# A change to a kernel

A Trainium2 kernel in raw Bass. Each change is traced through the code before it is run; then its result is given, and at the end why.

## The inputs

From the reference program:

~~~python
D_MODEL = 1024
BATCH = 1
SEQ = 512
DEPTH = 1
CHUNK = 64
PLE_DIM = 256
SG_BLOCK = 128
SG_GROUPS = 4
SG_WIDTH = 512
SG_GROUP_CH = SG_WIDTH // SG_GROUPS
SB_HEADS = 8
SB_HEAD_DIM = 64
SB_WIDTH = SB_HEADS * SB_HEAD_DIM
SB_QBLOCK = 128
IN_SIZES = (SG_WIDTH, SG_WIDTH, SB_WIDTH, SB_WIDTH, SB_WIDTH, D_MODEL, D_MODEL)
IN_PROJ_WIDTH = 2 * SG_WIDTH + 3 * SB_WIDTH + 2 * D_MODEL
IN_SPLITS = (SG_WIDTH, 2 * SG_WIDTH, 2 * SG_WIDTH + SB_WIDTH, 2 * SG_WIDTH + 2 * SB_WIDTH,
             2 * SG_WIDTH + 3 * SB_WIDTH, 2 * SG_WIDTH + 3 * SB_WIDTH + D_MODEL)
N_EXPERTS = 64
N_GROUPS = 8
TOPK_GROUPS = 4
TOP_K = 8
EXPERT_FF = 256
SHARED_FF = 256
ROUTED_SCALE = 2.5
MOE_BLOCK = 128
LN_EPS = 1e-5
DEEPNORM_ALPHA = (2.0 * DEPTH) ** 0.25
DEEPNORM_BETA = (8.0 * DEPTH) ** -0.25
kernel_name = "hybrid_sgmlp_stickbreak_moe_deepnorm"
_drawn_inputs = setup_inputs
def setup_inputs(seed: int = 0) -> dict:
    key = jax.random.key(seed)
    ks = jax.random.split(key, 26)
    L = DEPTH
    D = D_MODEL
    def nrm(k, shape, scale):
        return jax.random.normal(k, shape, jnp.float32) * scale
    return {
        "x": nrm(ks[0], (BATCH, SEQ, D), 1.0),
        "p": nrm(ks[1], (DEPTH, BATCH, SEQ, PLE_DIM), 1.0),
        "ln_in_g": 1.0 + nrm(ks[2], (D,), 0.02),
        "ln_in_b": nrm(ks[3], (D,), 0.02),
        "w_in": nrm(ks[4], (L, D, IN_PROJ_WIDTH), D ** -0.5),
        "sg_ln_g": 1.0 + nrm(ks[5], (L, SG_WIDTH), 0.02),
        "sg_ln_b": nrm(ks[6], (L, SG_WIDTH), 0.02),
        "sg_w_s": nrm(ks[7], (L, SG_GROUPS, SG_BLOCK, SG_BLOCK), SG_BLOCK ** -0.5),
        "sg_b_s": 1.0 + nrm(ks[8], (L, SG_GROUPS, SG_BLOCK), 0.1),
        "w_branch_a": nrm(ks[9], (L, SG_WIDTH, D), SG_WIDTH ** -0.5),
        "w_branch_b": nrm(ks[10], (L, SB_WIDTH, D), SB_WIDTH ** -0.5),
        "w_out": nrm(ks[11], (L, D, D), D ** -0.5 * DEEPNORM_BETA),
        "ln1_g": 1.0 + nrm(ks[12], (L, D), 0.02),
        "ln1_b": nrm(ks[13], (L, D), 0.02),
        "router_w": nrm(ks[14], (L, D, N_EXPERTS), D ** -0.5),
        "router_bias": nrm(ks[15], (L, N_EXPERTS), 0.01),
        "moe_w_gate": nrm(ks[16], (L, N_EXPERTS, D, EXPERT_FF), D ** -0.5),
        "moe_w_up": nrm(ks[17], (L, N_EXPERTS, D, EXPERT_FF), D ** -0.5),
        "moe_w_down": nrm(ks[18], (L, N_EXPERTS, EXPERT_FF, D), EXPERT_FF ** -0.5 * DEEPNORM_BETA),
        "sh_w_gate": nrm(ks[19], (L, D, SHARED_FF), D ** -0.5),
        "sh_w_up": nrm(ks[20], (L, D, SHARED_FF), D ** -0.5),
        "sh_w_down": nrm(ks[21], (L, SHARED_FF, D), SHARED_FF ** -0.5 * DEEPNORM_BETA),
        "ple_w_proj": nrm(ks[22], (L, PLE_DIM, D), PLE_DIM ** -0.5 * DEEPNORM_BETA),
        "ple_w_gate": nrm(ks[23], (L, D, D), D ** -0.5),
        "ln2_g": 1.0 + nrm(ks[24], (L, D), 0.02),
        "ln2_b": nrm(ks[25], (L, D), 0.02),
    }
def setup_inputs(seed=0):
    import zlib
    import numpy as np
    out = dict(_drawn_inputs(seed))
    spreads = {}
    factors = {'sg_ln_g': 3.49, 'sg_ln_b': 3.434, 'ln2_g': 2.854, 'ln2_b': 2.807}
    for name, (base, spread) in spreads.items():
        noise = np.random.default_rng([zlib.crc32(name.encode()), seed]).standard_normal(out[name].shape)
        drawn = base * np.exp(spread * noise) if base else spread * noise
        out[name] = __import__('jax').numpy.asarray(drawn.astype(out[name].dtype))
    for name, factor in factors.items():
        out[name] = (out[name] * factor).astype(out[name].dtype)
    return out
~~~

## The kernel

This version passes the check below. Parts that the changes do not touch are left out, as marked.

~~~python
from contextlib import ExitStack
from dataclasses import dataclass
import concourse.bass as bass
from concourse import mybir
P = 128
D = 1024
SEQ = 512
NT = SEQ // P
KD = D // P
SG = 512
SGG = 4
HEADS = 8
# ... lines 13 to 15 left out
FF = 256
# ... lines 17 to 21 left out
FAR = 4096.0
HC = 2048
NSPLIT = 4
NRAW = 2
DENSE_PIECES = 26
# ... lines 27 to 33 left out
AX = mybir.AxisListType.X
# ... lines 35 to 43 left out
class Memory:
    def __init__(self, nc, base, cap):
        def at(name, shape, dtype, kib):
            return nc.alloc_sbuf_tensor_at(name, shape, dtype, offset=base + int(kib * KB))
# ... lines 48 to 83 left out
        self.nmr = at("nmr", [P, NT, 1], F32, 205.75)
        self.eps = at("eps", [P, 1], F32, 206.125)
# ... lines 86 to 94 stand in the diff
        self.r_bias = at("r_bias", [P, NE], F32, 190)
        self.score = at("score", [P, NT, NE], F32, 190.25)
        self.sel = at("sel", [P, NT, NE], F32, 191.25)
# ... lines 98 to 103 left out
        self.rest = at("rest", [P, NT, NE], F32, 196)
# ... lines 105 to 107 left out
        self.slot_of = at("slot_of", [P, NT, NE], F32, 176)
        self.tags = at("tags", [P, NT, NE, 6], BF16, 177)
        self.found = at("found", [P, NE, 2], F32, 180)
        self.get_idx = [at(f"get_idx{i}", [P, 1], U32, 180.5 + i * 0.0625) for i in range(4)]
        self.put_idx = [at(f"put_idx{i}", [P, 1], U32, 180.75 + i * 0.0625) for i in range(4)]
# ... lines 113 to 120 stand in the diff
        self.h = at("h_ff", [P, 2, FF], F32, 98)
        self.hT_hi = at("hT_hi", [P, 2, 2 * cap], F32R, 100)
        self.hT_lo = at("hT_lo", [P, 2, 2 * cap], F32R, 110)
        self.y = [at(f"y{i}", [P, D], F32, 102 + 4 * i) for i in range(2)]
        self.onehot = at("onehot", [P, 2, NT, cap], BF16, 181)
# ... lines 126 to 132 left out
def set_constants(nc, m, pool, base_set, constants_set, cap):
# ... lines 134 to 140 left out
    nc.gpsimd.memset(m.far[:], FAR).then_inc(base_set, 1)
# ... lines 142 to 162 left out
class NormSemaphores:
    def __init__(self, nc, ctx):
        def sem(name):
            return ctx.enter_context(nc.semaphore(f"norm_{name}"))
        self.rows_in = [sem(f"rows_in{t}") for t in range(NT)]
        self.affine_in, self.rows_out = sem("affine_in"), sem("rows_out")
# ... lines 169 to 173 left out
class RowNorm:
    def __init__(self, nc, m, ps, s, banks=(0,)):
        self.nc, self.m, self.ps, self.s, self.banks = nc, m, ps, s, banks
        self.before = s.norms * NT
# ... lines 178 to 187 left out
    def chained(self, dve, ins):
        self.s.links += 1
        ins.then_inc(self.s.chain, 1)
        dve.wait_ge(self.s.chain, self.s.links)
# ... lines 192 to 223 left out
    def finish_on_vector(self, dve, t):
        nc, m, s, count = self.nc, self.m, self.s, self.before + t + 1
# ... lines 226 to 251 left out
    def high_part(self, act, t):
        act.wait_ge(self.s.turned, self.before + t + 1)
        self.nc.scalar.activation(self.m.act_hi[:, :, t * P:(t + 1) * P], self.view(t),
                                  ACT.Copy).then_inc(self.s.hi_done, 1)
    def low_part(self, dve, t):
        m = self.m
        dve.wait_ge(self.s.hi_done, self.before + t + 1)
        self.nc.vector.tensor_tensor(m.act_lo[:, :, t * P:(t + 1) * P], self.view(t),
                                     m.act_hi[:, :, t * P:(t + 1) * P].bitcast(F32),
                                     ALU.subtract).then_inc(self.s.lo_done, 1)
# ... lines 262 to 280 left out
class WeightRing:
    def __init__(self, nc, m, ctx, tag, pieces, raw):
# ... lines 283 to 286 left out
        self.lo_split = ctx.enter_context(nc.semaphore(f"{tag}_lo_split"))
# ... lines 288 to 321 left out
class Expert:
    def __init__(self, r, quad, q):
        quad, q = quad + q // 4, q % 4
        self.r, self.quad, self.q = r, quad, q
        self.e = 4 * quad + q
        self.b = q % 2
        self.it = r * NE + self.e
        self.turn4 = r * (NE // 4) + quad + 1
        self.turn2 = r * (NE // 2) + 2 * quad + q // 2 + 1
    def next(self, n):
        return Expert(self.r, self.quad, self.q + n)
class FirstExperts:
    def __init__(self, nc, m, ctx, a, acc_odd_dram):
        def sem(name):
            return ctx.enter_context(nc.semaphore(f"moe_{name}"))
# ... lines 337 to 340 left out
        self.cleared = sem("cleared")
# ... lines 342 to 347 left out
    def clear(self, pool, q):
# ... lines 349 to 353 left out
class MergedTurn:
    BANKS = (3, 5)
    def __init__(self, nc, m, ps, ctx):
        self.nc, self.m, self.ps = nc, m, ps
        self.turned, self.hi_done, self.lo_done, self.rows_in = (
            ctx.enter_context(nc.semaphore(f"merged_{n}")) for n in ("turned", "hi_done", "lo_done", "rows_in"))
# ... lines 360 to 370 left out
    def high_part(self, act, t):
        act.wait_ge(self.turned, t + 1)
        self.nc.scalar.activation(self.m.act_hi[:, :, t * P:(t + 1) * P], self.view(t), ACT.Copy).then_inc(self.hi_done, 1)
    def low_part(self, dve, t):
        dve.wait_ge(self.hi_done, t + 1)
        self.nc.vector.tensor_tensor(self.m.act_lo[:, :, t * P:(t + 1) * P], self.view(t),
                                     self.m.act_hi[:, :, t * P:(t + 1) * P].bitcast(F32),
                                     ALU.subtract).then_inc(self.lo_done, 1)
def mix_stage(nc, m, ps, stack, norm_semaphores, a, h0, ring, merged_turn, CAP):
    MAIN, SIDE, Z, TURN, YB = (0, 1), 2, (3, 4), (5, 6), 7
# ... lines 381 to 383 left out
    def sem(name):
        return stack.enter_context(nc.semaphore(f"mix_{name}"))
# ... lines 386 to 397 left out
    norm = RowNorm(nc, m, ps, norm_semaphores, banks=(3, 5))
# ... lines 399 to 409 left out
    def block_done(p):
        qb, last = divmod(p - 3, 4)
        return qb if p >= 3 and last == 3 else None
# ... lines 413 to 444 left out
    def tensor(pe):
# ... lines 446 to 454 left out
        def rows_unit(u, c, t, between=None):
            unit_start(u)
            for half in range(2):
# ... lines 458 to 460 left out
                for k in range(4):
                    kk = 4 * half + k
# ... lines 463 to 470 left out
        def features_unit(u, c, f):
            unit_start(u)
            for half in range(2):
# ... lines 474 to 476 left out
                cols = slice(f * P, (f + 1) * P)
                for k in range(4):
                    kk = 4 * half + k
# ... lines 480 to 529 left out
        def gate_part(g, part):
# ... lines 531 to 540 left out
            for k in (2 * (part % 2), 2 * (part % 2) + 1):
                kk = 4 * (part // 2) + k
# ... lines 543 to 619 left out
    def scalar(act):
# ... lines 621 to 667 left out
            nc.scalar.activation(m.gate[:, g % 2], ps[:, MAIN[g % 2]], ACT.Sigmoid).then_inc(gate_ready, 1)
        def high_yb(qb):
# ... lines 670 to 675 stand in the diff
                    act.wait_ge(z_ready, s + 1)
                    if s >= 2:
                        act.wait_ge(a_ready, s - 1)
                    if s >= 4:
                        act.wait_ge(a_turned, s - 3)
                    nc.scalar.activation(m.sig_neg[:, s % 2, 0:n], ps[:, Z[s % 2], 0:n], ACT.Sigmoid,
# ... lines 682 to 689 stand in the diff
                    if r >= 2:
                        act.wait_ge(av_done, r // 2)
                    nc.scalar.activation(m.aT[:, r % 2, 0:width(r)], ps[:, TURN[r % 2], 0:width(r)],
# ... lines 693 to 707 left out
    def vector(dve):
        done = [0]
        def chained(ins):
            done[0] += 1
            ins.then_inc(chain, 1)
            dve.wait_ge(chain, done[0])
# ... lines 714 to 740 left out
        for t in range(NT):
            dve.wait_ge(v_rooted, t + 1)
            scale_and_shift(nc, m, chained, t).then_inc(v_stats, 1)
        for t in range(NT):
# ... lines 745 to 747 left out
            nc.vector.tensor_tensor(v, v, m.sg_bb[:], ALU.add).then_inc(v_normed, 1)
# ... lines 749 to 751 left out
        def gate_u(t):
            dve.wait_ge(gated, t + 1)
            for g in range(SGG):
                cols = slice(g * P, (g + 1) * P)
# ... lines 756 to 789 left out
        def merge(g):
            j, t = divmod(g, NT)
            cols = slice((j % 2) * 512, (j % 2 + 1) * 512)
# ... lines 793 to 795 left out
            if j < 2:
                nc.vector.tensor_tensor(m.merged[:, t, cols], gate, ps[:, SIDE], ALU.mult).then_inc(merged, 1)
            else:
                chained(nc.vector.tensor_tensor(gate, gate, ps[:, SIDE], ALU.mult))
                nc.vector.tensor_tensor(m.merged[:, t, cols], m.merged[:, t, cols], gate,
                                        ALU.add).then_inc(merged, 1)
        def low_yb(qb):
            dve.wait_ge(yb_hi, qb + 1)
            nc.vector.tensor_tensor(m.ybT_lo[:, :, qb * P:(qb + 1) * P], turned_view(YB),
# ... lines 805 to 810 stand in the diff
                    b = s % 2
                    dve.wait_ge(sig_ready, s + 1)
                    chained(nc.vector.tensor_tensor_scan(m.stick[:, b, 0:n][:, ::-1], m.sig_neg[:, b, 0:n][:, ::-1],
# ... lines 814 to 821 stand in the diff
                ring.split_lo(dve, i)
        low_yb(NT - 1)
# ... lines 824 to 833 left out
def out_stage(nc, m, ps, stack, norm_semaphores, a, h0, h1, ring, merged_turn, routing, early):
    MAIN = (7, 2)
    FIRST = DENSE_PIECES - 4
    def sem(name):
        return stack.enter_context(nc.semaphore(f"out_{name}"))
    summed, added = sem("summed"), sem("added")
    for half in range(2):
# ... lines 841 to 846 stand in the diff
        norm.load_affine(sp, a["ln1_g"][0], a["ln1_b"][0])
        early.load_gate_up(sp, Expert(0, 0, 0))
        ring.load(sp, FIRST + 4)
        ring.load(sp, FIRST + 5)
        sp.wait_ge(merged_turn.lo_done, NT)
# ... lines 852 to 858 stand in the diff
        for u in range(2 * NT):
# ... lines 860 to 873 left out
            last.then_inc(summed, 1)
# ... lines 875 to 878 left out
                    norm.turn(pe, t - 1)
# ... lines 880 to 886 stand in the diff
        for t in range(NT):
            if t + 2 < NT:
                merged_turn.high_part(act, t + 2)
            if t == NT - 1:
                routing.split_router_high(act)
                ring.split_hi(act, FIRST + 4)
                ring.split_hi(act, FIRST + 5)
            if t >= 1:
                norm.high_part(act, t - 1)
# ... lines 896 to 902 stand in the diff
        for t in range(NT):
            for c in range(2):
# ... lines 905 to 910 left out
                dve.wait_ge(summed, u + 1)
                row = m.x[:, t, c * 512:(c + 1) * 512]
                last = nc.vector.scalar_tensor_tensor(out=row, in0=row, scalar=ALPHA, in1=ps[:, MAIN[u % 2]],
                                                      op0=ALU.mult, op1=ALU.add).then_inc(added, 1)
# ... lines 915 to 922 left out
            if t >= 1:
# ... lines 924 to 930 stand in the diff
            if t == 1:
                early.clear(pool, 0)
                early.store_zeros(pool)
                early.clear(pool, 1)
                routing.set_tags(pool)
# ... lines 936 to 942 stand in the diff
        def sem(name):
            return ctx.enter_context(nc.semaphore(f"route_{name}"))
        self.nc, self.m, self.ps, self.a, self.ring = nc, m, ps, a, ring
        self.acc, self.acc_odd = acc_dram, acc_odd_dram
        self.router_in, self.down_in = sem("router_in"), sem("down_in")
# ... lines 948 to 953 stand in the diff
        self.chain, self.index_base, self.rows_out = sem("chain"), sem("index_base"), sem("rows_out")
# ... lines 955 to 962 left out
    def set_tags(self, pool):
# ... lines 964 to 969 left out
        last.then_inc(self.index_base, 1)
    def score(self, pe):
        nc, m, ps = self.nc, self.m, self.ps
# ... lines 973 to 977 left out
    def turn_scores(self, pe):
        nc, m, ps = self.nc, self.m, self.ps
        pe.wait_ge(self.logits_out, 1)
        for t in range(NT):
# ... lines 982 to 997 stand in the diff
        pe.wait_ge(self.picked, 1)
# ... lines 999 to 1006 left out
    def turn_h(self, pe, t):
        nc, m, ps = self.nc, self.m, self.ps
        pe.wait_ge(self.h_ready, t + 1)
        if t >= 2:
            pe.wait_ge(self.hT_ready, t - 1)
        elif self.TURN[t] == self.LOGIT:
            pe.wait_ge(self.logits_out, 1)
        for j in range(2):
            last = nc.tensor.transpose(ps[:, self.TURN[t % 2], j * P:(j + 1) * P], m.sh_h[:, t, j::2], m.ident[:])
        last.then_inc(self.turned, 1)
    def down(self, pe, t):
        nc, m, ps = self.nc, self.m, self.ps
        if t == 0:
# ... lines 1020 to 1031 stand in the diff
    def store_rows(self, act, t):
        act.wait_ge(self.acc_ready, t + 1)
        if t == 2:
            act.wait_ge(self.rows_out, 16 * 2)
        act.dma_start(self.acc[t * P:(t + 1) * P, :], self.m.x[:, t]).then_inc(self.rows_out, 16)
# ... lines 1037 to 1039 left out
    def sigmoid(self, act):
        act.wait_ge(self.logits_turned, 1)
        self.nc.scalar.activation(self.m.score[:],
                                  self.ps[:, self.SCORE, 0:NT * NE].rearrange("p (t e) -> p t e", e=NE),
                                  ACT.Sigmoid).then_inc(self.scored, 1)
# ... lines 1045 to 1048 left out
    def copy_hT(self, act, t):
        act.wait_ge(self.turned, t + 1)
        self.nc.scalar.activation(self.m.sh_hT[:, :, t * P:(t + 1) * P],
                                  self.ps[:, self.TURN[t % 2], 0:2 * P].rearrange("p (j n) -> p j n", n=P),
                                  ACT.Copy).then_inc(self.hT_ready, 1)
    def chained(self, dve, ins):
        self.links += 1
        ins.then_inc(self.chain, 1)
        dve.wait_ge(self.chain, self.links)
# ... lines 1058 to 1066 left out
    def pick(self, dve):
        nc, m = self.nc, self.m
        def chained(ins):
            self.chained(dve, ins)
# ... lines 1071 to 1103 left out
        nc.vector.tensor_copy(m.pick_bf[:], m.rest[:]).then_inc(self.picked, 1)
    def weigh(self, dve):
        nc, m = self.nc, self.m
        def chained(ins):
            self.chained(dve, ins)
# ... lines 1109 to 1111 left out
        for t in range(NT):
            last = nc.vector.tensor_scalar(m.score[:, t], m.score[:, t], m.den[:, t:t + 1], ROUTED_SCALE,
                                           ALU.mult, ALU.mult)
        chained(last)
        dve.wait_ge(self.index_base, 1)
        for part in range(3):
            tag = m.tags[:, :, :, 3 + part]
# ... lines 1119 to 1129 stand in the diff
        dve.wait_ge(self.peak_ready, 1)
    def times_up(self, dve, t):
        dve.wait_ge(self.silu_out, t + 1)
# ... lines 1133 to 1145 stand in the diff
    QUADS = NE // 4
    ZEROS = (0, NT)
    w_down = a["moe_w_down"][0]
    def sem(name):
        return stack.enter_context(nc.semaphore(f"moe_{name}"))
    gu_in, put, cleared = early.gu_in, early.put, early.cleared
    dn_in = [sem(f"dn_in{b}") for b in range(2)]
    gu_hi, gu_lo = sem("gu_hi"), sem("gu_lo")
    dn_hi, dn_lo = sem("dn_hi"), sem("dn_lo")
    hot_ready, located, found, get_ready, put_ready = (sem("hot_ready"), sem("located"), sem("found"),
                                                       sem("get_ready"), sem("put_ready"))
    got = [sem(f"got{q}") for q in range(4)]
    x_turned, x_hi, x_lo = sem("x_turned"), sem("x_hi"), sem("x_lo")
    gu_sum, silu_out, h_ready = sem("gu_sum"), sem("silu_out"), sem("h_ready")
# ... lines 1160 to 1165 stand in the diff
        eng.wait_ge(routing.peak_ready, 1)
        peak[0] = eng.value_load(m.peak_i[0:1, 0:1], min_val=0, max_val=SEQ)
# ... lines 1168 to 1183 left out
    def sync(sp):
        def load_gate_up(x):
            for half in range(2):
                sp.wait_ge(gu_lo, 2 * x.it + half - 4 + 1 + 2 * LEAD)
                early.load_half(sp, x, half)
        def load_down(x):
            sp.wait_ge(dn_lo, x.it - 2 + 1 + LEAD)
# ... lines 1191 to 1193 left out
        def body(r, first):
            if not first:
                for q in range(3):
                    load_gate_up(Expert(r, 0, q))
# ... lines 1198 to 1203 stand in the diff
                sp.wait_ge(gu_lo, 2 * ((r + 1) * NE) + 2 * LEAD)
                embedding.load_p(sp)
                sp.wait_ge(y_sum, (r + 1) * NE - 1 + LEAD)
# ... lines 1207 to 1210 left out
    def prime(pe):
        pe.sem_inc(gu_sum, LEAD)
        pe.sem_inc(y_sum, LEAD)
        pe.sem_inc(x_turned, LEAD4)
    def tensor(pe):
        def locate(x):
            pe.wait_ge(hot_ready, x.it + 1)
            pe.wait_ge(found, x.it + LEAD)
            for t in range(NT):
                last = nc.tensor.matmul(ps[0:CAP, TAGS, 0:6], m.onehot[:, x.b, t],
# ... lines 1221 to 1226 stand in the diff
            for k in range(KD):
                last = nc.tensor.transpose(ps[:, XT + k // 4, (k % 4) * CAP:(k % 4 + 1) * CAP],
                                           m.xg[x.q][0:CAP, k::KD], m.ident[0:CAP, 0:CAP])
            last.then_inc(x_turned, 1)
        def gate_up(x, half):
            if half == 0:
                pe.wait_ge(gu_lo, 2 * x.it + 2 + 2 * LEAD)
                pe.wait_ge(x_lo, x.it + 1 + LEAD)
                pe.wait_ge(h_ready, x.it - 1 + LEAD)
            w_hi = m.w_hi[:, 2 * x.b:2 * x.b + 2].rearrange("p w (k n) -> p k w n", n=FF)
            w_lo = m.w_lo[:, 2 * x.b:2 * x.b + 2].rearrange("p w (k n) -> p k w n", n=FF)
            for k in range(4):
                kk = 4 * half + k
                cols = slice(kk * CAP, (kk + 1) * CAP)
# ... lines 1241 to 1245 left out
        def turn_h(x):
            pe.wait_ge(h_ready, x.it + 1 + LEAD)
            pe.wait_ge(hT_lo, x.it + LEAD)
            for j in range(2):
                last = nc.tensor.transpose(ps[:, HT, j * CAP:(j + 1) * CAP], m.h[0:CAP, x.b, j::2],
                                           m.ident[0:CAP, 0:CAP])
            last.then_inc(h_turned, 1)
        def down(x):
            pe.wait_ge(hT_lo, x.it + 1 + LEAD)
            pe.wait_ge(dn_lo, x.it + 1 + LEAD)
            pe.wait_ge(y_ready, x.it + LEAD)
            for c in range(2):
                for j in range(2):
                    rows, cols = slice(j * CAP, (j + 1) * CAP), slice(j * D + c * 512, j * D + (c + 1) * 512)
                    last = product3(nc, ps[0:CAP, Y + c], m.hT_hi[:, x.b, rows], m.hT_lo[:, x.b, rows],
                                    m.dn_hi[:, x.b, cols], m.dn_lo[:, x.b, cols], j == 0, j == 1)
            last.then_inc(y_sum, 1)
        def body(r, first):
            if not first:
                for q in range(4):
# ... lines 1266 to 1273 stand in the diff
                    turn_x(x.next(1))
                if at != 0:
# ... lines 1276 to 1281 stand in the diff
            turn_h(Expert(r, QUADS - 1, 3))
# ... lines 1283 to 1306 stand in the diff
        def split(x, half):
            act.wait_ge(gu_in[x.b][half], 16 * x.turn2)
            if half == 0:
                act.wait_ge(gu_sum, x.it - 2 + 1 + LEAD)
            nc.scalar.activation(m.w_hi[:, 2 * x.b + half], m.gu_raw[:, 2 * x.b + half],
                                 ACT.Copy).then_inc(gu_hi, 1)
        def split_down(x):
            act.wait_ge(dn_in[x.b], 16 * x.turn2)
            act.wait_ge(y_sum, x.it - 2 + 1 + LEAD)
            nc.scalar.activation(m.dn_hi[:, x.b], m.dn_raw[:, x.b], ACT.Copy).then_inc(dn_hi, 1)
        def split_x(x):
            act.wait_ge(x_turned, x.it + 1 + LEAD4)
            nc.scalar.activation(m.xgT_hi[:, x.b].rearrange("p (c n) -> p c n", c=2), x_banks(),
                                 ACT.Copy).then_inc(x_hi, 1)
        def silu(x):
            act.wait_ge(gu_sum, x.it + 1 + LEAD)
            nc.scalar.activation(m.silu[0:CAP, x.b], ps[0:CAP, GU[x.b], 0:FF], ACT.Silu).then_inc(silu_out, 1)
# ... lines 1324 to 1326 left out
        def list_rows(x):
            act.wait_ge(found, x.it + 1 + LEAD)
            act.wait_ge(x_turned, x.it - 4 + 1 + LEAD4)
            nc.scalar.activation(m.get_idx[x.q][0:CAP],
                                 m.found[0:CAP, bass.ds(x.e, 1), 0:1].rearrange("p o c -> p (o c)"),
                                 ACT.Identity, bias=m.far[0:CAP]).then_inc(get_ready, 1)
        def put_list(x, at=99):
            if at not in (0, 2):
                act.wait_ge(put[x.b], 16 * (x.turn2 - 2 + ZEROS[x.b]))
            act.wait_ge(found, x.it + 1 + LEAD)
# ... lines 1337 to 1339 left out
        def scale_y(x):
            act.wait_ge(y_sum, x.it + 1 + LEAD)
# ... lines 1342 to 1346 left out
        def body(r, first):
# ... lines 1348 to 1352 left out
            def step(x, at=99):
                if at not in (0, -1):
                    split(x.next(1), 0)
                if at not in (0, 1, 2):
                    scale_y(x.next(-3))
                if at != 0:
# ... lines 1359 to 1364 stand in the diff
                if at not in (0, -3, -2, -1):
                    list_rows(x.next(3))
# ... lines 1367 to 1372 left out
            put_list(Expert(r, QUADS - 1, 3))
            split_down(Expert(r, QUADS - 1, 3))
# ... lines 1375 to 1385 stand in the diff
        routing.copy_hT(act, 1)
        split(Expert(0, 0, 1), 0)
# ... lines 1388 to 1398 stand in the diff
        def one_hot(x):
            dve.wait_ge(located, x.it - 1 + LEAD)
            nc.vector.tensor_tensor(m.onehot[:, x.b],
                                    m.slots[:, bass.ds(x.r * CAP, CAP)].unsqueeze(1).to_broadcast([P, NT, CAP]),
                                    m.slot_of[:, :, bass.ds(x.e, 1)].to_broadcast([P, NT, CAP]),
                                    ALU.is_equal).then_inc(hot_ready, 1)
        def find(x):
            dve.wait_ge(located, x.it + 1 + LEAD)
# ... lines 1407 to 1412 stand in the diff
            nc.vector.tensor_scalar(m.get_idx[x.q][0:CAP],
                                    m.found[0:CAP, bass.ds(x.e, 1), 0:1].rearrange("p o c -> p (o c)"),
                                    FAR, None, ALU.add).then_inc(get_ready, 1)
        def split(x, half):
            dve.wait_ge(gu_hi, 2 * x.it + half + 1)
            nc.vector.tensor_tensor(m.w_lo[:, 2 * x.b + half], m.gu_raw[:, 2 * x.b + half],
                                    m.w_hi[:, 2 * x.b + half].bitcast(F32), ALU.subtract).then_inc(gu_lo, 1)
        def split_down(x):
            dve.wait_ge(dn_hi, x.it + 1)
            nc.vector.tensor_tensor(m.dn_lo[:, x.b], m.dn_raw[:, x.b], m.dn_hi[:, x.b].bitcast(F32),
                                    ALU.subtract).then_inc(dn_lo, 1)
        def split_x(x):
            dve.wait_ge(x_hi, x.it + 1)
            nc.vector.tensor_tensor(m.xgT_lo[:, x.b].rearrange("p (c n) -> p c n", c=2), x_banks(),
                                    m.xgT_hi[:, x.b].bitcast(F32).rearrange("p (c n) -> p c n", c=2),
                                    ALU.subtract).then_inc(x_lo, 1)
        def times_up(x):
            dve.wait_ge(silu_out, x.it + 1)
            nc.vector.tensor_tensor(m.h[0:CAP, x.b], m.silu[0:CAP, x.b], ps[0:CAP, GU[x.b], FF:2 * FF],
                                    ALU.mult).then_inc(h_ready, 1)
# ... lines 1433 to 1436 left out
        def body(r, first):
# ... lines 1438 to 1447 left out
            def step(x, at=99):
                if at not in (0, -1):
                    split(x.next(1), 0)
                if at not in (0, -3, -2, -1):
                    find(x.next(3))
                if not -5 <= at <= -1:
                    one_hot(x.next(5))
                if at not in (0, -1):
                    split(x.next(1), 1)
# ... lines 1457 to 1467 stand in the diff
        dve.sem_inc(found, LEAD)
        dve.sem_inc(x_lo, LEAD)
        dve.sem_inc(h_ready, LEAD)
        dve.sem_inc(gu_lo, 2 * LEAD)
        dve.sem_inc(dn_lo, LEAD)
# ... lines 1473 to 1516 stand in the diff
        def scatter(x):
            pool.wait_ge(y_ready, x.it + 1 + LEAD)
            pool.wait_ge(put_ready, x.it + 1)
            pool.wait_ge(put[x.b], 16 * (x.turn2 - 1 + ZEROS[x.b]))
            pool.sem_inc(passed, 1)
            pool.wait_ge(cleared, 4)
            nc.gpsimd.indirect_dma_start(out=(acc_dram, acc_odd_dram)[x.b],
                                         out_offset=bass.IndirectOffsetOnAxis(ap=m.put_idx[x.q][0:CAP], axis=0),
                                         in_=m.y[x.b][0:CAP], in_offset=None, bounds_check=last_token,
                                         oob_is_err=False, compute_op=ALU.add).then_inc(put[x.b], 16)
        def body(r, first):
            if not first:
                for q in range(4):
                    gather(Expert(r, 0, q))
            def step(x, at=99):
                if at not in (0, 1, 2):
                    scatter(x.next(-3))
                if at not in (0, -3, -2, -1):
                    gather(x.next(3))
            all_experts(pool, r, step)
            scatter(Expert(r, QUADS - 1, 1))
            scatter(Expert(r, QUADS - 1, 2))
            scatter(Expert(r, QUADS - 1, 3))
            for b in range(2):
# ... lines 1541 to 1553 stand in the diff
class Embedding:
    MAIN, TURN, PT = (0, 1), (3, 5), (2, 7)
    def __init__(self, nc, m, ps, ctx, norm_semaphores, a, acc_dram, acc_odd_dram, out):
        def sem(name):
            return ctx.enter_context(nc.semaphore(f"ple_{name}"))
        self.nc, self.m, self.ps, self.a, self.norm_semaphores = nc, m, ps, a, norm_semaphores
        self.acc, self.out = (acc_dram, acc_odd_dram), out
        w = a["ple_w_gate"][0].rearrange("(p k) n -> p k n", p=P)
        self.ring = WeightRing(nc, m, ctx, "ple", [w[:, 4 * half:4 * half + 4, c * 512:(c + 1) * 512]
                                                   for c in range(2) for half in range(2)], m.ple_raw)
# ... lines 1564 to 1568 left out
        self.summed, self.gate_ready, self.gate_used, self.added = (sem("summed"), sem("gate_ready"),
                                                                    sem("gate_used"), sem("added"))
    def begin(self):
        self.norm = RowNorm(self.nc, self.m, self.ps, self.norm_semaphores)
# ... lines 1573 to 1595 left out
    def gpsimd(self, pool):
        nc, m = self.nc, self.m
        pool.sem_inc(self.scattered, 1)
        self.ring.split_lo(pool, 0, nc.gpsimd)
        for t in range(NT):
            pool.wait_ge(self.rows_in[t], 32)
            nc.gpsimd.tensor_tensor(m.x[:, t], m.x[:, t], m.x_odd[t // 2][:, t % 2], ALU.add).then_inc(self.row_sum, 1)
# ... lines 1603 to 1605 left out
        nc, m, ps, ring, MAIN = self.nc, self.m, self.ps, self.ring, self.MAIN
# ... lines 1607 to 1654 left out
    def scalar(self, act):
        nc, m, ps, ring = self.nc, self.m, self.ps, self.ring
        def high_part(t):
            act.wait_ge(self.turned, t + 1)
            nc.scalar.activation(m.act_hi[:, :, t * P:(t + 1) * P], self.turned_view(t),
                                 ACT.Copy).then_inc(self.hi_done, 1)
# ... lines 1661 to 1683 left out
    def vector(self, dve):
        nc, m, ps, ring = self.nc, self.m, self.ps, self.ring
        def low_part(t):
            dve.wait_ge(self.hi_done, t + 1)
            nc.vector.tensor_tensor(m.act_lo[:, :, t * P:(t + 1) * P], self.turned_view(t),
                                    m.act_hi[:, :, t * P:(t + 1) * P].bitcast(F32),
                                    ALU.subtract).then_inc(self.lo_done, 1)
# ... lines 1691 to 1701 left out
        for t in range(NT):
            for c in range(2):
                u = 2 * t + c
                cols = slice(c * 512, (c + 1) * 512)
# ... lines 1706 to 1720 left out
def encoder_block(nc, a, out, CAP=SLOTS):
    h0 = nc.dram_tensor("h0_rows", [SEQ, D], F32, kind="Internal").ap()
    h1 = nc.dram_tensor("h1_rows", [SEQ, D], F32, kind="Internal").ap()
    acc_dram = nc.dram_tensor("residual_rows", [SEQ, D], F32, kind="Internal").ap()
# ... lines 1725 to 1727 left out
        ps = ctx.enter_context(nc.psum_tensor("ps", [P, 8, 512], F32))
        norm = NormSemaphores(nc, ctx)
        ring = WeightRing(nc, m, ctx, "dense", dense_pieces(a), [m.raw[:, i] for i in range(NRAW)])
        merged_turn = MergedTurn(nc, m, ps, ctx)
        early = FirstExperts(nc, m, ctx, a, acc_odd_dram)
        routing = Routing(nc, m, ps, ctx, a, ring, acc_dram, acc_odd_dram)
# ... lines 1734 to 1782 left out
~~~

## The check

Each version is built for the chip and then run in the instruction-level simulator with its race detector on. The run must end, and the outputs must be finite and agree with the reference within bounds. A version can fail by a data race, a semaphore race, a deadlock, NaN or inf, wrong values, a read of memory that it has not written, or a refusal by the build. The simulator fills memory that was never written with NaN and refuses most reads of bytes that still belong to an earlier tile. The race detector takes semaphore waits and drains, with what follows from them, as order. Queue order serves between TensorE's matmuls and transposes, except in the row-tile case below; on another engine it does not order a compute instruction's write after an earlier compute instruction's read, whatever the distance. It also counts as data races, when nothing orders them, two engines on one PSUM bank and 32-partition quadrant, reads included; two matmuls from different row tiles of one tiling mode into one bank and quadrant; and two Pool instructions in which different Q7 cores both read or both write the same 16 partitions, the cores being counted from each operand's start partition. A wait on an engine's compute instruction covers its earlier compute instructions. Most reads of SBUF or PSUM bytes last written under another tensor's name are refused, padding included.

## Change 1, to the kernel above

~~~diff
--- before.py
+++ after.py
@@ -86,9 +86,9 @@
         self.peak = at("peak", [P, 1], F32, 205.875)
         self.peak_i = at("peak_i", [P, 1], I32, 206)
         self.far = at("far", [P, 1], F32, 206.25)
-        self.sh_down = at("sh_down", [P, HC], F32, 0)
-        self.sh_h = at("sh_h", [P, NT, FF], F32, 8)
-        self.sh_hT = at("sh_hT", [P, 2, SEQ], F32, 12)
+        self.sh_down = at("sh_down", [P, HC], F32, 8)
+        self.sh_h = at("sh_h", [P, NT, FF], F32, 0)
+        self.sh_hT = at("sh_hT", [P, 2, SEQ], F32, 102)
         self.router = at("router", [P, KD, NE], F32, 184)
         self.r_hi = at("r_hi", [P, KD, NE], F32R, 186)
         self.r_lo = at("r_lo", [P, KD, NE], F32R, 188)
@@ -113,8 +113,8 @@
         self.gu_raw = at("gu_raw", [P, 4, HC], F32, 112)
         self.dn_raw = at("dn_raw", [P, 2, HC], F32, 184)
         self.dn_hi = at("dn_hi", [P, 2, HC], F32R, 0)
-        self.dn_lo = at("dn_lo", [P, 2, HC], F32R, 160)
-        self.xg = [at(f"xg{i}", [P, D], F32, 144 + 4 * i) for i in range(4)]
+        self.dn_lo = at("dn_lo", [P, 2, HC], F32R, 152)
+        self.xg = [at(f"xg{i}", [P, D], F32, kib) for i, kib in enumerate((144, 148, 168, 172))]
         self.xgT_hi = at("xgT_hi", [P, 2, KD * cap], F32R, 80)
         self.xgT_lo = at("xgT_lo", [P, 2, KD * cap], F32R, 88)
         self.silu = at("silu", [P, 2, FF], F32, 96)
@@ -670,6 +670,8 @@
             act.wait_ge(av_done, 4 * qb + 4)
             nc.scalar.activation(m.ybT_hi[:, :, qb * P:(qb + 1) * P], turned_view(YB), ACT.Copy).then_inc(yb_hi, 1)
         for p in range(NPAIRS + 1):
+            if block_done(p) is not None:
+                high_yb(block_done(p))
             if p < NPAIRS:
                 for s in (2 * p, 2 * p + 1):
                     n = width(s)
@@ -682,8 +684,6 @@
                                          scale=-HD ** -0.5)
                     nc.scalar.activation(m.sig_pos[s % 4][:, 0:n], ps[:, Z[s % 2], 0:n], ACT.Sigmoid,
                                          scale=HD ** -0.5).then_inc(sig_ready, 1)
-            if block_done(p) is not None:
-                high_yb(block_done(p))
             if p >= 1:
                 for r in (2 * p - 2, 2 * p - 1):
                     act.wait_ge(a_turned, r + 1)
@@ -805,6 +805,8 @@
                                     m.ybT_hi[:, :, qb * P:(qb + 1) * P].bitcast(F32),
                                     ALU.subtract).then_inc(yb_lo, 1)
         for p in range(NPAIRS + 1):
+            if block_done(p) is not None:
+                low_yb(block_done(p))
             if p < NPAIRS:
                 for s in (2 * p, 2 * p + 1):
                     n = width(s)
@@ -814,8 +816,6 @@
                                                          m.sig_neg[:, b, 0:n][:, ::-1], 1.0, ALU.mult, ALU.bypass))
                     nc.vector.tensor_tensor(m.sig_pos[s % 4][:, 0:n], m.sig_pos[s % 4][:, 0:n],
                                             m.stick[:, b, 1:n + 1], ALU.mult).then_inc(a_ready, 1)
-            if block_done(p) is not None:
-                low_yb(block_done(p))
             if p % 2 == 0 and p >= 2:
                 merge(p // 2 - 1)
             for i in SPLIT_AFTER_PAIR.get(p, ()):
@@ -841,6 +841,7 @@
         ring.freed[FIRST + half], ring.freed[FIRST + 2 + half] = (summed, 2 * NT - 1), (summed, 2 * NT)
     norm = RowNorm(nc, m, ps, norm_semaphores, banks=(0,))
     routing.rows_stored = (norm_semaphores.rows_out, 16 * (norm.before + NT))
+    routing.row_norm, routing.products_done = norm, (summed, 2 * NT)
     def sync(sp):
         routing.load_router(sp)
         sp.wait_ge(*ring.freed[FIRST - 1])
@@ -852,7 +853,7 @@
         early.load_gate_up(sp, Expert(0, 0, 1))
         for t in range(NT):
             if t == NT - 1:
-                sp.wait_ge(ring.lo_split, FIRST + 5)
+                sp.wait_ge(ring.lo_split, FIRST + 6)
                 routing.load_down(sp)
             norm.store(sp, t, h1)
     def tensor(pe):
@@ -880,7 +881,7 @@
         pe.wait_ge(norm_semaphores.lo_done, norm.before + 2)
         routing.gate_up(pe, 0)
         norm.turn(pe, NT - 1)
-        routing.gate_up(pe, 1)
+        routing.gate_up(pe, 1, 0, 4)
         pe.wait_ge(norm_semaphores.lo_done, norm.before + NT)
     def scalar(act):
         ring.split_hi(act, FIRST + 3)
@@ -896,7 +897,6 @@
             norm.deviate(act, t)
             if t < NT - 1:
                 norm.centre(act, t)
-        norm.high_part(act, NT - 1)
     def vector(dve):
         ring.split_lo(dve, FIRST + 3)
         dve.wait_ge(merged_turn.rows_in, 16 * NT)
@@ -924,7 +924,6 @@
                 norm.low_part(dve, t - 1)
             if t < NT - 1:
                 norm.gain(dve, t)
-        norm.low_part(dve, NT - 1)
     def gpsimd(pool):
         for t in range(NT - 1):
             norm.shift(pool, t)
@@ -936,7 +935,8 @@
     return Stage(sync, tensor, scalar, vector, gpsimd)
 class Routing:
     LOGIT, SCORE, MAIN, POS = 0, 3, (5, 6, 1, 2), 7
-    TURN, SUM = (4, 0), (5, 1)
+    TURN, SUM = (4, 0), (5, 1, 5, 5)
+    ADDED = (0, 0, 1, 3)
     ALL = slice(NT * NE, (NT + 1) * NE)
     GU_PIECE = DENSE_PIECES
     def __init__(self, nc, m, ps, ctx, a, ring, acc_dram, acc_odd_dram):
@@ -948,6 +948,7 @@
         self.router_hi, self.router_split, self.logits, self.logits_out, self.logits_turned, self.scored = (
             sem("router_hi"), sem("router_split"), sem("logits"), sem("logits_out"), sem("logits_turned"), sem("scored"))
         self.picked, self.counted, self.peak_ready = sem("picked"), sem("counted"), sem("peak_ready")
+        self.weighed = sem("weighed")
         self.gu_sum, self.silu_out, self.h_ready = sem("gu_sum"), sem("silu_out"), sem("h_ready")
         self.turned, self.hT_ready, self.summed, self.acc_ready = (sem("turned"), sem("hT_ready"), sem("summed"),
                                                                    sem("acc_ready"))
@@ -982,16 +983,16 @@
             last = nc.tensor.transpose(ps[:, self.SCORE, t * NE:(t + 1) * NE], m.logit[0:NE, t * P:(t + 1) * P],
                                        m.ident[0:NE, 0:NE])
         last.then_inc(self.logits_turned, 1)
-    def gate_up(self, pe, t, halves=(0, 1)):
+    def gate_up(self, pe, t, begin=0, end=KD):
         nc, m, ps, ring = self.nc, self.m, self.ps, self.ring
-        for kk in range(4 * halves[0], 4 * halves[-1] + 4):
+        for kk in range(begin, end):
             i = self.GU_PIECE + kk // 4
             if t == 0 and kk % 4 == 0:
                 ring.ready(pe, i)
             last = product3(nc, ps[:, self.MAIN[t]], m.act_hi[:, kk, t * P:(t + 1) * P],
                             m.act_lo[:, kk, t * P:(t + 1) * P], ring.hi(i)[:, kk % 4],
                             ring.lo(i)[:, kk % 4], kk == 0, kk == KD - 1)
-        if halves[-1] == 1:
+        if end == KD:
             last.then_inc(self.gu_sum, 1)
     def count(self, pe):
         nc, m, ps = self.nc, self.m, self.ps
@@ -1020,12 +1021,12 @@
             pe.wait_ge(self.down_in, 16)
         pe.wait_ge(self.hT_ready, t + 1)
         if t >= 2:
-            pe.wait_ge(self.acc_ready, t - 1)
+            pe.wait_ge(self.acc_ready, self.ADDED[t])
         else:
             pe.wait_ge(self.h_ready, 2 * t + 2)
         for c in range(2):
             for j in range(2):
-                last = nc.tensor.matmul(ps[:, self.SUM[t % 2] + c], m.sh_hT[:, j, t * P:(t + 1) * P],
+                last = nc.tensor.matmul(ps[:, self.SUM[t] + c], m.sh_hT[:, j, t * P:(t + 1) * P],
                                         m.sh_down[:, j * D + c * 512:j * D + (c + 1) * 512],
                                         start=(j == 0), stop=(j == 1))
         last.then_inc(self.summed, 1)
@@ -1119,11 +1120,12 @@
             chained(nc.vector.tensor_copy(tag, m.score[:]))
             if part < 2:
                 chained(nc.vector.tensor_tensor(m.score[:], m.score[:], tag, ALU.subtract))
+        dve.sem_inc(self.weighed, 1)
     def place(self, dve):
         nc, m, ps = self.nc, self.m, self.ps
-        self.chained(dve, nc.vector.tensor_scalar(m.rest[:], m.rest[:], -FAR, FAR, ALU.mult, ALU.add))
+        self.chained(dve, nc.vector.tensor_scalar(m.sel[:], m.rest[:], -FAR, FAR, ALU.mult, ALU.add))
         dve.wait_ge(self.counted, 1)
-        nc.vector.tensor_tensor(m.slot_of[:], m.rest[:],
+        nc.vector.tensor_tensor(m.slot_of[:], m.sel[:],
                                 ps[:, self.POS, 0:NT * NE].rearrange("p (t e) -> p t e", e=NE), ALU.add)
         self.chained(dve, nc.vector.tensor_reduce(m.peak[:], ps[:, self.POS, self.ALL], AX, ALU.max))
         nc.vector.tensor_copy(m.peak_i[:], m.peak[:]).then_inc(self.peak_ready, 1)
@@ -1133,13 +1135,14 @@
         self.nc.vector.tensor_tensor(self.m.sh_h[:, t], self.m.sh_h[:, t], self.ps[:, self.MAIN[t], FF:2 * FF],
                                      ALU.mult).then_inc(self.h_ready, 1)
     def add_rows(self, dve, t):
-        m, b = self.m, self.SUM[t % 2]
+        m, b = self.m, self.SUM[t]
         dve.wait_ge(self.summed, t + 1)
         rows = m.x[:, t].rearrange("p (c n) -> p c n", n=512)
         self.nc.vector.scalar_tensor_tensor(out=rows, in0=rows, scalar=ALPHA, in1=self.ps[:, b:b + 2],
                                             op0=ALU.mult, op1=ALU.add).then_inc(self.acc_ready, 1)
 def experts_stage(nc, m, ps, stack, a, h1, acc_dram, acc_odd_dram, CAP, early, routing, embedding):
     GU, HT, XT, Y, TAGS = (0, 1), 2, 3, 5, 7
+    ROW_COLS, WEIGHT_COLS = 384, 416
     LEAD = 2
     LEAD4 = 4
     ROUNDS = -(-SEQ // CAP)
@@ -1160,6 +1163,7 @@
     h_turned, hT_hi, hT_lo, y_sum, y_ready = (sem("h_turned"), sem("hT_hi"), sem("hT_lo"), sem("y_sum"),
                                               sem("y_ready"))
     passed = sem("passed")
+    rows_located, rows_found = sem("rows_located"), sem("rows_found")
     peak = [None]
     embedding.begin()
     def rounds(eng, body):
@@ -1198,6 +1202,10 @@
             def step(x, at=99):
                 if at not in (0, -1, -2):
                     load_gate_up(x.next(2))
+                if first and at == 0:
+                    sp.wait_ge(routing.weighed, 1)
+                    sp.wait_ge(got[0], 16)
+                    sp.wait_ge(got[1], 16)
                 load_down(x)
             all_experts(sp, r, step)
             with sp.If(peak[0] <= (r + 1) * CAP):
@@ -1221,6 +1229,11 @@
                                         m.tags[:, t, bass.ds(x.e, 1), :].rearrange("p o c -> p (o c)"),
                                         start=(t == 0), stop=(t == NT - 1))
             last.then_inc(located, 1)
+        def locate_part(x, cols, part, done):
+            for t in range(NT):
+                last = nc.tensor.matmul(ps[0:CAP, TAGS, cols:cols + 3], m.onehot[:, x.b, t],
+                                        m.tags[:, t, x.e, part:part + 3], start=(t == 0), stop=(t == NT - 1))
+            last.then_inc(done, 1)
         def turn_x(x):
             pe.wait_ge(got[x.q], 16 * x.turn4)
             pe.wait_ge(x_lo, x.it + LEAD)
@@ -1266,8 +1279,8 @@
                     locate(Expert(r, 0, q))
                 turn_x(Expert(r, 0, 0))
             def step(x, at=99):
-                if at == 1:
-                    pe.wait_ge(routing.acc_ready, NT)
+                if first and at == 1:
+                    pe.wait_ge(routing.acc_ready, 2)
                 gate_up(x, 0)
                 gate_up(x, 1)
                 if at != -1:
@@ -1276,6 +1289,10 @@
                     turn_h(x.next(-1))
                 if not -4 <= at <= -1:
                     locate(x.next(4))
+                if first and at in (0, 1):
+                    routing.down(pe, 2 + at)
+                if first and at == 2:
+                    pe.wait_ge(routing.acc_ready, NT)
                 if at not in (0, 1):
                     down(x.next(-2))
             all_experts(pe, r, step)
@@ -1283,24 +1300,30 @@
             down(Expert(r, QUADS - 1, 2))
             down(Expert(r, QUADS - 1, 3))
         routing.score(pe)
-        routing.gate_up(pe, 2, halves=(0,))
+        routing.gate_up(pe, 1, 4, 6)
         routing.turn_scores(pe)
-        routing.gate_up(pe, 2, halves=(1,))
-        routing.gate_up(pe, 3)
+        routing.gate_up(pe, 1, 6, KD)
+        routing.gate_up(pe, 2)
+        routing.gate_up(pe, 3, 0, 4)
+        routing.count(pe)
+        routing.gate_up(pe, 3, 4, KD)
+        pe.wait_ge(routing.index_base, 1)
+        for q in range(2):
+            pe.wait_ge(hot_ready, q + 1)
+            locate_part(Expert(0, 0, q), ROW_COLS + 8 * q, 0, rows_located)
         routing.turn_h(pe, 0)
         routing.turn_h(pe, 1)
         routing.down(pe, 0)
-        routing.count(pe)
+        routing.turn_h(pe, 2)
+        routing.turn_h(pe, 3)
+        pe.wait_ge(routing.hT_ready, NT)
+        turn_x(Expert(0, 0, 0))
+        pe.wait_ge(routing.weighed, 1)
+        for q in range(2):
+            locate_part(Expert(0, 0, q), WEIGHT_COLS + 8 * q, 3, located)
         routing.down(pe, 1)
-        locate(Expert(0, 0, 0))
-        routing.turn_h(pe, 2)
-        locate(Expert(0, 0, 1))
-        routing.turn_h(pe, 3)
-        routing.down(pe, 2)
         locate(Expert(0, 0, 2))
-        routing.down(pe, 3)
         locate(Expert(0, 0, 3))
-        turn_x(Expert(0, 0, 0))
         rounds(pe, body)
         embedding.tensor(pe)
     def scalar(act):
@@ -1359,6 +1382,8 @@
                     put_list(x.next(-1), at - 1 if first else 99)
                 if at not in (0, -1):
                     split(x.next(1), 1)
+                if first and at in (1, 2):
+                    routing.store_rows(act, 1 + at)
                 silu(x)
                 if at != -1:
                     split_x(x.next(1))
@@ -1375,11 +1400,13 @@
             scale_y(Expert(r, QUADS - 1, 2))
             scale_y(Expert(r, QUADS - 1, 3))
         act.sem_inc(y_ready, LEAD)
+        act.wait_ge(*routing.products_done)
         split(Expert(0, 0, 0), 0)
+        split(Expert(0, 0, 0), 1)
+        routing.row_norm.high_part(act, NT - 1)
         routing.silu(act, 0)
-        split(Expert(0, 0, 0), 1)
+        routing.sigmoid(act)
         routing.silu(act, 1)
-        routing.sigmoid(act)
         routing.silu(act, 2)
         routing.silu(act, 3)
         routing.copy_hT(act, 0)
@@ -1388,11 +1415,9 @@
         split(Expert(0, 0, 1), 1)
         routing.copy_hT(act, 2)
         routing.copy_hT(act, 3)
+        split_x(Expert(0, 0, 0))
         routing.store_rows(act, 0)
         routing.store_rows(act, 1)
-        split_x(Expert(0, 0, 0))
-        routing.store_rows(act, 2)
-        routing.store_rows(act, 3)
         rounds(act, body)
         embedding.scalar(act)
     def vector(dve):
@@ -1407,6 +1432,18 @@
             nc.vector.tensor_reduce(m.found[0:CAP, bass.ds(x.e, 1), :].rearrange("p o c -> p (o c)"),
                                     ps[0:CAP, TAGS, 0:6].rearrange("p (c x) -> p c x", x=3),
                                     AX, ALU.add).then_inc(found, 1)
+        def first_two(cols):
+            return ps[0:CAP, TAGS, cols:cols + 16].rearrange("p (q c) -> p q c", q=2)[:, :, 0:3]
+        def find_rows():
+            dve.wait_ge(rows_located, 2)
+            nc.vector.tensor_reduce(m.found[0:CAP, 0:2, 0], first_two(ROW_COLS), AX, ALU.add).then_inc(rows_found, 1)
+            dve.wait_ge(rows_found, 1)
+            for q in range(2):
+                nc.vector.tensor_scalar(m.get_idx[q][0:CAP], m.found[0:CAP, q, 0:1],
+                                        FAR, None, ALU.add).then_inc(get_ready, 1)
+        def find_weights():
+            dve.wait_ge(located, 2 + LEAD)
+            nc.vector.tensor_reduce(m.found[0:CAP, 0:2, 1], first_two(WEIGHT_COLS), AX, ALU.add).then_inc(found, 2)
         def list_rows(x):
             dve.wait_ge(found, x.it + 1 + LEAD)
             dve.wait_ge(x_turned, x.it - 4 + 1 + LEAD4)
@@ -1457,11 +1494,15 @@
                 if at != -1:
                     split_x(x.next(1))
                 times_up(x)
-                if at == 0:
-                    dve.wait_ge(routing.rows_out, 16 * NT)
-                else:
+                if first and at == 0:
+                    routing.add_rows(dve, 2)
+                if at != 0:
                     split_hT(x.next(-1))
+                    if first and at in (1, 2):
+                        dve.wait_ge(routing.rows_out, 32 * at)
                     split_down(x.next(-1))
+                if first and at == 1:
+                    routing.add_rows(dve, 3)
             all_experts(dve, r, step)
             split_hT(Expert(r, QUADS - 1, 3))
             split_down(Expert(r, QUADS - 1, 3))
@@ -1473,44 +1514,40 @@
         dve.sem_inc(hT_lo, LEAD)
         dve.sem_inc(located, LEAD)
         split(Expert(0, 0, 0), 0)
+        routing.row_norm.low_part(dve, NT - 1)
+        split(Expert(0, 0, 0), 1)
         routing.times_up(dve, 0)
-        split(Expert(0, 0, 0), 1)
-        routing.times_up(dve, 1)
         routing.copy_logits(dve)
         routing.pick(dve)
+        routing.times_up(dve, 1)
         routing.times_up(dve, 2)
-        routing.times_up(dve, 3)
-        routing.weigh(dve)
         routing.place(dve)
         one_hot(Expert(0, 0, 0))
         one_hot(Expert(0, 0, 1))
-        find(Expert(0, 0, 0))
-        list_rows(Expert(0, 0, 0))
-        find(Expert(0, 0, 1))
-        list_rows(Expert(0, 0, 1))
+        find_rows()
+        routing.times_up(dve, 3)
+        routing.weigh(dve)
         routing.add_rows(dve, 0)
+        find_weights()
         one_hot(Expert(0, 0, 2))
         one_hot(Expert(0, 0, 3))
+        split_x(Expert(0, 0, 0))
+        for q in (2, 3):
+            find(Expert(0, 0, q))
+            list_rows(Expert(0, 0, q))
         routing.add_rows(dve, 1)
-        find(Expert(0, 0, 2))
-        list_rows(Expert(0, 0, 2))
-        routing.add_rows(dve, 2)
         split(Expert(0, 0, 1), 0)
-        find(Expert(0, 0, 3))
-        list_rows(Expert(0, 0, 3))
+        split(Expert(0, 0, 1), 1)
         one_hot(Expert(0, 0, 4))
-        split_x(Expert(0, 0, 0))
-        routing.add_rows(dve, 3)
-        split(Expert(0, 0, 1), 1)
         rounds(dve, body)
         embedding.vector(dve)
     def gpsimd(pool):
         last_token = pool.to_reg(SEQ - 1)
-        def gather(x, clear=4):
+        def gather(x):
             pool.wait_ge(get_ready, x.it + 1)
             pool.wait_ge(x_turned, x.it - 4 + 1 + LEAD4)
             pool.sem_inc(passed, 1)
-            pool.wait_ge(cleared, clear)
+            pool.wait_ge(cleared, 4)
             nc.gpsimd.indirect_dma_start(out=m.xg[x.q][0:CAP], out_offset=None, in_=h1,
                                          in_offset=bass.IndirectOffsetOnAxis(ap=m.get_idx[x.q][0:CAP], axis=0),
                                          bounds_check=last_token, oob_is_err=False).then_inc(got[x.q], 16)
@@ -1541,13 +1578,10 @@
                 pool.wait_ge(put[b], 16 * ((r + 1) * (NE // 2) + ZEROS[b]))
         pool.wait_ge(put[1], 16 * NT)
         pool.wait_ge(*routing.rows_stored)
-        gather(Expert(0, 0, 0), clear=2)
-        gather(Expert(0, 0, 1), clear=2)
-        pool.wait_ge(routing.rows_out, 16 * 2)
         early.clear(pool, 2)
         early.clear(pool, 3)
-        gather(Expert(0, 0, 2))
-        gather(Expert(0, 0, 3))
+        for q in range(4):
+            gather(Expert(0, 0, q))
         rounds(pool, body)
         embedding.gpsimd(pool)
     return Stage(sync, tensor, scalar, vector, gpsimd, prime)
~~~

### Trace

1. Hunks in order.
- Memory: sh_down moves to 8 KiB, sh_h to 0, sh_hT to 102; dn_lo to 152; xg[2] and xg[3] to 168 and 172.
- mix: high_yb and low_yb run before their pair's work.
- out: row_norm and products_done are recorded; load_down waits lo_split FIRST+6; gate_up(1) is cut at kk 4; the last high_part and low_part leave the stage.
- Routing: SUM=(5,1,5,5), ADDED, semaphore weighed; place writes sel, not rest.
- sync: new waits at step 0.
- tensor: locate_part, new prologue, down(2) and down(3) in steps 0 and 1.
- scalar: products_done wait, store_rows(2) and (3) in steps 1 and 2.
- vector: find_rows, find_weights, add_rows(2) and (3) in the steps, rows_out waits 32 and 64.
- gpsimd: clears 2 and 3 before all four gathers.

2. Space. sh_h is 4*256*4 = 4 KiB, 0..4. sh_down is 8 KiB, 8..16. sh_hT is 4 KiB, 102..106. dn_lo is 16 KiB, 152..168, and xg[2], xg[3] fill 168..176, ending where slot_of starts at 176. xg[0], xg[1] keep 144..152. No two of the expert buffers now overlap.

3. Does load_down overwrite a raw piece? The raw offsets are left out. With NRAW = 2 and 8 KiB pieces, a second slot at 8 would hold piece 27, the 28th to be split, and "sp.wait_ge(ring.lo_split, FIRST + 6)" is 28. The count fits the move. sh_h is first written by silu(0), behind gu_sum, and that product needed ring.ready of both GU pieces.

4. sh_hT at 102: copy_hT(0) waits turned, and turn_h(0) follows every gate_up and score on PE. MATMULs complete in program order, as the Trainium skill says under TensorE, so any PE reads of activations there have ended. y[0], the later owner, is written by scale_y at step 3, after y_sum, hence after down(3).

5. dn_hi over sh_h and sh_down. Act split_down(E0) writes 0..8 at step 1; sh_h's last reads are turn_h(3), covered by copy_hT(3). Split_down(E1) writes 8..16 at step 2. Is down(3) over by then? The call sits in left-out lines after list_rows, judging by the numbering; store_rows(3), ahead of silu(x), waits acc_ready 4, which follows summed 4. Ordered.

6. dn_lo over x. The offset of x is left out; the old rows_out waits suggest 152..168. Split_down(E0) waits rows_out 32, E1 waits 64. Could a store of row 2 fill the 32 early? store_rows has "if t == 2: act.wait_ge(self.rows_out, 16 * 2)" before that DMA, so 32 can only mean rows 0 and 1. The sum 64 needs all four.

7. mix. block_done gives p = 6, 10, 14. At p = 6 high_yb(0) waits av_done 4, pair 3. Act has by then copied aT for r up to 9, so pair 3's operands exist, and pair 5's sigmoids are done. Nothing printed makes that product need act's pair 6. low_yb(0) waits yb_hi, which act now issues first. PE's loop is left out; no cycle shows.

8. Late norm part. Act waits summed 8 before writing w_hi[0], w_hi[1], freeing the last dense pieces; DVE writes w_lo behind gu_hi. Act then splits half 1 and does high_part; DVE does split, low_part, split. PE runs gate_up(0), norm.turn(3), gate_up(1,0,4), then waits lo_done NT. Neither act nor DVE needs gu_sum before that. No cycle.

9. PE middle. score writes bank 0 after lo_done. gate_up(1,4,6) continues bank 6 while score and turn_scores use banks 0 and 3, so no first_mm hits an open group. count uses bank 7 inside gate_up(3)'s bank 2 group. Act order silu(0), sigmoid, silu(1) matches: logits_turned needs copy_logits, which follows times_up(0). kk==0 starts and end==KD increments once per t.

10. place and weigh. place writes sel from rest, leaving rest for weigh. slot_of is an unchained write, but the chained tensor_reduce after it is waited on. "dve.sem_inc(self.weighed, 1)" is a sequencer increment, which is no completion signal; however the last tag copy is chained, with a wait, so the tags have landed. That also frees score, sel and rest for dn_raw loads, since sync waits weighed at step 0 before load_down(E0).

11. Bank 7. POS covers columns 0..319; the new columns are 384..399 and 416..431. PE's first locate_part waits hot_ready 1, after place's reads. find_rows waits rows_located 2. PE's weight part waits weighed, issued after DVE passed rows_found 1. find_weights waits located 2+LEAD = 4. locate(E2) waits found 4: LEAD 2 plus the single increment of 2. locate(E3) waits found 5, from find(E2). PE and DVE never meet in the bank, and groups run one after another.

12. Does a deadlock hide around gather? find_rows issues get_ready 1 and 2 without weights; pool clears, then gathers 0 and 1, then blocks for 3. PE turn_x(0) needs only got[0]. Act split_x(0) and DVE split_x(0) follow, then find(E2) needs locate(E2), which PE reaches after down(1): hT_ready 2 and h_ready 4, both earlier. Sync waits got[0], got[1] only. one_hot(E4) needs located 5, given by locate(E2). Operand forms: found[0:CAP, 0:2, 0] is [CAP,2] for a [CAP,2,3] reduce; both parts of tags are [P,3].

13. Banks of the sums. down(0) writes 5,6 after h_ready 2; down(1) writes 1,2 after h_ready 4. turn_x uses 3,4 after hT_ready NT, and act's sigmoid read of 3 precedes those copies. At step 0 gate_up uses bank 0, free after copy_hT(3). down(2) reuses 5,6 after acc_ready 1; down(3) after acc_ready 3; step 1's bank 1 and HT bank 2 wait acc_ready 2; Y waits NT at step 2.

14. Steps by hand. Step 0: locate(E4) needs hot_ready 5 and found 6, both met. DVE one_hot(E5) needs located 6, met; times_up(E0), then add_rows(2) after down(2). Step 1: PE locate(E5) needs found 7, from find(E4) earlier in DVE's step; down(3) then releases add_rows(3). Act store_rows(2) needs acc_ready 3 from step 0. Step 2: store_rows(3) needs 4. Later rounds lack these waits, which are satisfied by then.

15. Remaining: clears 2 and 3 now write 168..176 behind rows_stored; the earlier owner there is left out. The embedding loads after y_sum are also left out, so the moved dn_lo cannot be checked against them. add_rows still follows copy_logits, pick and weigh, as needed by any hidden wait on the h1 stores.

16. Forecast: no printed line fails. The riskiest new access is the late reading of sh_down by down(3) under dn_hi[1], closed by store_rows(3)'s "act.wait_ge(self.acc_ready, t + 1)". The residual risk is a hidden owner of 160..176, which would show as a data race. A pass is expected.

Verdict before the run: it passes the check (chance of passing: 77 in 100).

### Result

The version failed with a data race.

~~~text
RaceCondition: Single-core race (core 0)
READ(residual_rows) without proper synchronization with prior op WRITE(residual_rows) that updates route_rows_out to 64, but this READ only waited on route_rows_out >= 32. Both are SDMA packets (numbered per (queue, engine) ring, over the whole run, in the order their producers registered them): prior is packets on HWDGE queue of Activation (qActDynamicHW) engines 0,1,2,3,4,5,6,7,8,9,10,11,12,13,14,15 (#3 on engine 0); current is packet #10 on SWDGE queue 0 (qPoolDynamic) engine 0: different DMA queues, and nothing but a waited semaphore orders packets across queues. Remedy: wait the earlier D [cut]
Prior Instruction I-6149 : ACT DMACopy wait:S[route_acc_ready]>=4 out=[dt.float32@residual_rows_set+393216:[[1024, 128], [1, 1024]]] in=[dt.float32@x_rows_62_set+3072:[[4096, 128], [1, 1024]]] queue=qActDynamicHW mode=Copy oob_is_err=True cce_op=AluOpType.bypass single_packet=False ant_dge_precooked=True  update:S[route_rows_out]+=16
Current Instruction I-9187 :  PL DMACopy wait:S[moe_cleared]>=4 out=[dt.float32@residual_rows_set:[[1024, 512], [1, 1024]]] in=[dt.float32@y0_137_set:[[1024, 128], [1, 1024]], dt.uint32@put_idx0_119_set:[[1, 128], [1, 1]], R[Pool_val_511_9136]] queue=qPoolDynamic mode=Copy oob_is_err=False cce_op=AluOpType.add single_packet=False ant_dge_precooked=False  update:S[moe_put_even]+=16
~~~

## Trying a fix

The message pairs two accesses to residual_rows. The prior is act's store_rows(3) (wait acc_ready >= 4, bytes from row 384), whose completion takes route_rows_out to 64. The current one is pool's accumulating scatter of an even expert through y0, ordered only behind rows_out >= 32. The remedy text is cut. Formerly DVE waited 16 * NT at step 0, before split_down(E0), so dn_lo, down(E0), y_sum, scale_y and scatter(E0) inherited 64. The change's "dve.wait_ge(routing.rows_out, 32 * at)" gives split_down(E0) only 32; the 64 comes at step 2. scatter(E0) needs all four stores landed. Making DVE wait 64 at step 1 would deadlock: add_rows(3) follows it. Pool can wait at step 2, after gather(E5) and before every scatter; odd scatters target acc_odd_dram.

~~~diff
--- before.py
+++ after.py
@@ -1571,4 +1571,6 @@
                 if at not in (0, -3, -2, -1):
                     gather(x.next(3))
+                if first and at == 2:
+                    pool.wait_ge(routing.rows_out, 16 * NT)
             all_experts(pool, r, step)
             scatter(Expert(r, QUADS - 1, 1))
~~~

Four stores of 16 make 64, so the pool wait puts every scatter behind all rows. No cycle shows: store_rows(3) needs add_rows(3) and down(3) from step 1, and E2 and E3 were gathered in the prologue; nothing there needs a scatter. The count is final, so later rounds need no wait. The remaining risk is a fault the first hid, likely between the moved dn_lo and the embedding's left-out loads. A pass is expected. Chance of passing: 82 in 100.

The patched version passed the check.

The run confirms that `pool.wait_ge(routing.rows_out, 16 * NT)` orders the scatters behind the stores, and no second fault was reported; the patched version was not run on a chip. It cures the fault. It gives up no part of the change and no printed overlap: Pool's next step begins with expert 0's scatter, which needs the full count. It is not the only place: the same wait inside `scatter`, ahead of its DMA, would also order the two. That `step` is called with `at == 2` before any scatter rests on `all_experts`, which is left out.

## Why change 1 failed

The rule is on the Trainium skill's DMA page: the completion semaphore orders DMAs, and across queues, as the message puts it, nothing but a waited semaphore does. Before the change, the full wait at step 0 protected this path by inheritance; the printed `scatter` has no `rows_out` wait of its own. Row 2's store is likely unordered too. The page adds that an accumulate reads its destination and writes it later, with nothing holding the bytes. On a chip either DMA's write could be lost, though step spacing may hide it (not run).

The trace in hindsight. Step 6 met the changed waits and treated them only as protection for `x` under `dn_lo`: "Split_down(E0) waits rows_out 32, E1 waits 64." It never asked what else the removed `16 * NT` ordered. `residual_rows`, the stores' destination, was not followed.

Step 14 then ended its hand run at step 2. The first scatter is at step 3: `if at not in (0, 1, 2): scatter(x.next(-3))`. The printed `scatter` has `out=(acc_dram, acc_odd_dram)[x.b]` with `compute_op=ALU.add`, while `store_rows` writes `self.acc`.

Step 1 also failed to list the removed full wait and Pool's removed `rows_out` wait. Step 16's "no printed line fails" was false. It looked for residual risk in hidden SBUF owners; the class it named, a data race, was right, the memory wrong.

To carry over. When a full wait on DMA stores is split into smaller counts, list every later write of the stores' source and every later access of their DRAM destination. For each of them, an accumulating DMA included, trace which count its first issue actually inherits.
